# A change to a kernel

A Trainium2 kernel in raw Bass. Each change is traced through the code before it is run; then its result is given, and at the end why.

## The inputs

From the reference program:

~~~python
D_MODEL = 1024
BATCH = 1
SEQ = 512
DEPTH = 1
CHUNK = 64
HEAD_DIM = 64
SWA_Q_HEADS = 8
SWA_KV_HEADS = 2
SWA_WINDOW = 128
WINDOW_CHUNKS = SWA_WINDOW // CHUNK
SWA_BLOCK = 128
FOX_HEADS = 4
SB_HEADS = 4
ATTN_BLOCK = 128
MIX_HEADS = SWA_Q_HEADS + FOX_HEADS + SB_HEADS
MIX_WIDTH = MIX_HEADS * HEAD_DIM
A_Q = SWA_Q_HEADS * HEAD_DIM
A_KV = SWA_KV_HEADS * HEAD_DIM
B_W = FOX_HEADS * HEAD_DIM
C_W = SB_HEADS * HEAD_DIM
IN_SPLITS = (A_Q, A_KV, A_KV, B_W, B_W, B_W, FOX_HEADS, C_W, C_W, C_W)
IN_WIDTH = A_Q + 2 * A_KV + 3 * B_W + FOX_HEADS + 3 * C_W
N_EXPERTS = 32
TOP_K = 4
D_EXPERT = D_MODEL
SWIGLU_LIMIT = 7.0
SWIGLU_ALPHA = 1.702
EXPERT_BLOCK = 256
EPS = 1e-5
kernel_name = "hybrid_chunk_causal_swa_fox_stickbreak_moe"
_drawn_inputs = setup_inputs
def setup_inputs(seed: int = 0) -> dict:
    key = jax.random.key(seed)
    ks = jax.random.split(key, 20)
    nrm = lambda k, shape, s: jax.random.normal(k, shape, jnp.float32) * s
    d = D_MODEL
    return {
        "x": nrm(ks[0], (BATCH, SEQ, d), 1.0),
        "c": nrm(ks[1], (BATCH, d), 1.0),
        "norm1_gain": 1.0 + nrm(ks[2], (DEPTH, d), 0.05),
        "norm2_gain": 1.0 + nrm(ks[3], (DEPTH, d), 0.05),
        "ada_w": nrm(ks[4], (DEPTH, d, 6 * d), 0.5 * d ** -0.5),
        "ada_b": nrm(ks[5], (DEPTH, 6 * d), 0.02),
        "w_in": nrm(ks[6], (DEPTH, d, IN_WIDTH), d ** -0.5),
        "attn_sinks": nrm(ks[7], (DEPTH, SWA_Q_HEADS), 1.0),
        "forget_bias": 1.0 + nrm(ks[8], (DEPTH, FOX_HEADS), 0.5),
        "mix_out_gain": 1.0 + nrm(ks[9], (DEPTH, MIX_WIDTH), 0.05),
        "w_out": nrm(ks[10], (DEPTH, MIX_WIDTH, d), MIX_WIDTH ** -0.5),
        "router_w": nrm(ks[11], (DEPTH, d, N_EXPERTS), d ** -0.5),
        "router_b": nrm(ks[12], (DEPTH, N_EXPERTS), 0.01),
        "expert_w_gate_up": nrm(ks[13], (DEPTH, N_EXPERTS, d, 2 * D_EXPERT), d ** -0.5),
        "expert_b_gate_up": nrm(ks[14], (DEPTH, N_EXPERTS, 2 * D_EXPERT), 0.02),
        "expert_w_down": nrm(ks[15], (DEPTH, N_EXPERTS, D_EXPERT, d), D_EXPERT ** -0.5),
        "expert_b_down": nrm(ks[16], (DEPTH, N_EXPERTS, d), 0.02),
        "final_gain": 1.0 + nrm(ks[17], (d,), 0.05),
    }
def setup_inputs(seed=0):
    import zlib
    import numpy as np
    out = dict(_drawn_inputs(seed))
    spreads = {}
    factors = {'attn_sinks': 64.0,
     'mix_out_gain': 2.738,
     'router_b': 12.698,
     'expert_b_gate_up': 8.0,
     'expert_b_down': 21.518}
    for name, (base, spread) in spreads.items():
        noise = np.random.default_rng([zlib.crc32(name.encode()), seed]).standard_normal(out[name].shape)
        drawn = base * np.exp(spread * noise) if base else spread * noise
        out[name] = __import__('jax').numpy.asarray(drawn.astype(out[name].dtype))
    for name, factor in factors.items():
        out[name] = (out[name] * factor).astype(out[name].dtype)
    return out
~~~

## The kernel

This version passes the check below. Parts that the changes do not touch are left out, as marked.

~~~python
from contextlib import ExitStack
import concourse.bass as bass
from concourse import mybir
F32 = mybir.dt.float32
F32R = mybir.dt.float32r
I32 = mybir.dt.int32
U32 = mybir.dt.uint32
ALU = mybir.AluOpType
ACT = mybir.ActivationFunctionType
AX = mybir.AxisListType
P = 128
SEQ, D = 512, 1024
NT, NK = SEQ // P, D // P
HD = 64
CW = 512
SWA_Q, SWA_KV, FOX, SB = 8, 2, 4, 4
HEADS = SWA_Q + FOX + SB
NE, TOPK = 32, 4
MAX_PASSES = NE + (SEQ * TOPK - NE) // P
NP_TAB = MAX_PASSES + 1
AB = 3
LIMIT, ALPHA, EPS = 7.0, 1.702, 1e-5
NEG = -1e30
QSCALE = HD ** -0.5
SLOTS = 6
KQ = 2
SPLITS = 8
GU_CHUNKS, DN_CHUNKS = 2 * D // CW, D // CW
CHUNKS = GU_CHUNKS + DN_CHUNKS
UPC = NK // KQ
UNITS = CHUNKS * UPC
POOL_Q = 1
USEMS = 8
UTURNS = UNITS // USEMS
LEAD = 2
C_QA, C_KA, C_VA = 0, 512, 640
C_QF, C_KF, C_VF, C_FL = 768, 1024, 1280, 1536
C_QS, C_KS, C_VS = 1540, 1796, 2052
KB = 1024
def build_program(nc, x, c, norm1_gain, norm2_gain, ada_w, ada_b, w_in, attn_sinks, forget_bias,
                  mix_out_gain, w_out, router_w, router_b, w_gu, b_gu, w_dn, b_dn, final_gain, out):
    ctx = ExitStack()
    with ctx:
        base = (nc.sbuf_base + 31) // 32 * 32
        def at(name, shape, dt, offset):
            return nc.alloc_sbuf_tensor_at(name, shape, dt, offset=base + offset)
        ring = at("ring", [P, SLOTS, NK, CW], F32, 0)
        cursor = [96 * KB]
        def small(name, shape, dt):
            size = 4
            for s in shape[1:]:
                size *= s
            t = at(name, shape, dt, cursor[0])
            cursor[0] += (size + 31) // 32 * 32
            return t
        ident = small("ident", [P, P], F32)
        ones = small("ones", [P, P], F32)
        tok_id = small("tok_id", [P, NT], F32)
# ... lines 59 to 61 left out
        etab = small("etab", [P, NP_TAB], F32)
        etab_i = small("etab_i", [P, NP_TAB], I32)
        iota_p = small("iota_p", [P, NP_TAB], F32)
        iota_e = small("iota_e", [P, NE], F32)
# ... lines 66 to 101 left out
        resid = at("resid", [P, NT, D], F32, R3 + 16 * KB)
# ... lines 103 to 135 left out
        top = at("top", [P, NT, 8], F32, R3 + 33 * KB + 640)
        topi = at("topi", [P, NT, 8], U32, R3 + 33 * KB + 768)
        topf = at("topf", [P, NT, TOPK], F32, R3 + 33 * KB + 896)
        hot = at("hot", [P, NT, TOPK, NE], F32, R3 + 34 * KB + 128)
        mask = at("mask", [P, NT, NE], F32, R3 + 36 * KB + 128)
        gates_e = at("gates_e", [P, NT, NE], F32, R3 + 36 * KB + 640)
        gsum = at("gsum", [P, NT, 2], F32, R3 + 37 * KB + 128)
        rest = R2
        hot_w = at("hot_w", [P, NT, TOPK, NE], F32, rest)
        count = at("count", [P, NE], F32, rest + 2 * KB)
        nblk = at("nblk", [P, 2, NE], F32, rest + 2 * KB + 128)
        pend = at("pend", [P, NE], F32, rest + 2 * KB + 384)
        pstart = at("pstart", [P, NE], F32, rest + 2 * KB + 512)
        start = at("start", [P, NE], F32, rest + 2 * KB + 640)
        from_pass = at("from_pass", [P, NE], F32, rest + 2 * KB + 768)
        pcmp = at("pcmp", [P, NP_TAB, NE], F32, rest + 3 * KB + 256)
        gT = at("gT", [NE, NT, P], F32, rest + 9 * KB + 256)
        bdn = at("bdn", [NE, D], F32, R1 + 8 * KB)
        bgu = at("bgu", [P, CW], F32, R1 + 12 * KB)
        mixt = at("mixt", [P, CW], F32, R1 + 14 * KB)
        m = [R0]
        def moe(name, shape, dt):
            size = 4
            for s in shape[1:]:
                size *= s
            t = at(name, shape, dt, m[0])
            m[0] += size
            return t
# ... lines 164 to 173 left out
        x_rows = moe("x_rows", [P, D], F32)
# ... lines 175 to 179 left out
        ids = moe("ids", [P, 8], I32)
# ... lines 181 to 188 left out
        bank = [ctx.enter_context(nc.psum_tensor(f"bank{i}", [P, 512], F32)) for i in range(8)]
        y_dram = nc.dram_tensor("y_slots", [SEQ * TOPK + P, D], F32, kind="Internal").ap()
        h2_dram = nc.dram_tensor("h2_rows", [SEQ, D], F32, kind="Internal").ap()
        res_dram = nc.dram_tensor("residual", [NT, P, D], F32, kind="Internal").ap()
        mod_dram = nc.dram_tensor("mod_row_dram", [1, 4 * D], F32, kind="Internal").ap()
        def sem(name):
            return ctx.enter_context(nc.semaphore(name))
        ring_loaded = [sem(f"ring_loaded{i}") for i in range(SLOTS)]
        (consts, c_in, x_got, gain_got, mod1_bias, small_got, late_got, x_again, bdn_got, bgu_got) = (sem(n) for n in (
            "consts", "c_in", "x_got", "gain_got", "mod1_bias", "small_got", "late_got", "x_again", "bdn_got", "bgu_got"))
        dve_chain, act_chain = sem("dve_chain"), sem("act_chain")
        c_sig, c_ready = sem("c_sig"), sem("c_ready")
        ssq_ready, var_ready, std_ready = sem("ssq_ready"), sem("var_ready"), sem("std_ready")
        ada_done, ada_read = sem("ada_done"), sem("ada_read")
        h_ready, ht_done, ht_read = sem("h_ready"), sem("ht_done"), sem("ht_read")
        proj_done, proj_read = sem("proj_done"), sem("proj_read")
        fz_ready, fl_ready, lfb_ready = sem("fz_ready"), sem("fl_ready"), sem("lfb_ready")
        score_done, score_read, max_ready, exp_ready, swa_ready, tri_ready, sb_read, stick_ready = (sem(n) for n in (
            "score_done", "score_read", "max_ready", "exp_ready", "swa_ready", "tri_ready", "sb_read", "stick_ready"))
        lf_ready, head_gain_got = sem("lf_ready"), sem("head_gain_got")
        acc_ready, sum_done, row_ready, row_stored = (sem(n) for n in ("acc_ready", "sum_done", "row_ready", "row_stored"))
        bias_got = [sem(f"bias_got{i}") for i in range(2)]
        pt_done, pt_read, pv_done, o_read_a, o_read_v = (sem(n) for n in ("pt_done", "pt_read", "pv_done", "o_read_a", "o_read_v"))
        hss_ready, hstd_ready, o_norm, ot_done, ot_read = (sem(n) for n in ("hss_ready", "hstd_ready", "o_norm", "ot_done", "ot_read"))
        mix_done, mix_read, x2_ready = sem("mix_done"), sem("mix_read"), sem("x2_ready")
        h2_ready, h2t_done, h2t_read, h2_stored = (sem(n) for n in ("h2_ready", "h2t_done", "h2t_read", "h2_stored"))
        router_done, gate_z, gate_e, gates_ready, mask_ready, rank_done, tables_ready = (sem(n) for n in (
            "router_done", "gate_z", "gate_e", "gates_ready", "mask_ready", "rank_done", "tables_ready"))
        bdn_ready = sem("bdn_ready")
        gt_done, gt_read, gb_done, gb_read, resid_ready, res_stored, bgu_ready = (sem(n) for n in (
            "gt_done", "gt_read", "gb_done", "gb_read", "resid_ready", "res_stored", "bgu_ready"))
        split_hi = [sem(f"split_hi{i}") for i in range(USEMS)]
        split_lo = [sem(f"split_lo{i}") for i in range(USEMS)]
        unit_used = [sem(f"unit_used{i}") for i in range(USEMS)]
        pick_step, pick_ready, pick_e_ready = sem("pick_step"), sem("pick_ready"), sem("pick_e_ready")
        ids_done, ids_ready, x_rows_got, xt_done, xt_hi_ready, xt_lo_ready = (sem(n) for n in (
            "ids_done", "ids_ready", "x_rows_got", "xt_done", "xt_hi_ready", "xt_lo_ready"))
# ... lines 226 to 243 left out
        PROJ = [(0, "T", t * P, qaT[:, t, :], QSCALE) for t in range(4)]
# ... lines 245 to 249 left out
        SWA_JOBS = len(PROJ)
# ... lines 251 to 253 left out
        SB_JOBS = len(PROJ)
        PROJ += [(3, "V", (0, 256 + FOX, [n * P]), (vf[:, n, :], flog[:, n, :]), 1.0) for n in range(NT)]
        GATE_JOBS = len(PROJ)
# ... lines 257 to 263 left out
        JOBS_OF = {}
        for j in range(SWA_JOBS, len(PROJ)):
            JOBS_OF.setdefault(j - SWA_JOBS, []).append(j)
        def ada_chunk(i):
            return [(0, CW, ada_v[:, :, i * CW:(i + 1) * CW])]
        STREAM = [(ada_chunk(i), ada_done, i + 1) for i in range(4)]
# ... lines 270 to 290 left out
        def slot_at(g):
            return g % RING0
# ... lines 293 to 298 left out
        EXPERT_SLOTS = [slot_at(G0), slot_at(G0 + 1), slot_at(G0 + 2), SLOTS - 1, slot_at(G0 + 3), slot_at(G0 + 4)]
        EXPERT_FREE = [STREAM[G0 - RING0 + i][1:] for i in range(3)] + [None] + [STREAM[G0 - RING0 + i][1:] for i in (3, 4)]
        def slot_of(ch):
            return EXPERT_SLOTS[ch]
        ADA_STEPS = [(m, k) for m in range(len(ada2_chunk)) for k in range(NK)]
        STEPS_TO = [min(min(3 * (j + 1), 24) + 4 * max(0, j - 9), len(ADA_STEPS)) for j in range(len(PROJ))]
        def ada_chunks_over(j):
            return STEPS_TO[j] // NK if j >= 0 else 0
        load0 = [loads[slot_of(ch)] + 1 for ch in range(CHUNKS)]
        def expert_chunk(e, ch):
            src, n = (w_gu, ch) if ch < GU_CHUNKS else (w_dn, ch - GU_CHUNKS)
            return src[0, bass.ds(e, 1)].rearrange("a (k p) n -> p (a k) n", p=P)[:, :, n * CW:(n + 1) * CW]
        ATT = [("swa", ch, 0) for ch in range(SEQ // HD)]
        SB0 = len(ATT)
        ATT += [("sb", n, h) for n in range(NT) for h in range(SB)]
        FOX0 = len(ATT)
        ATT += [("fox", n, h) for n in range(NT) for h in range(FOX)]
        NU = len(ATT)
        PT2 = SB0 + 10
        N_CONST = 19
        def turns(eng, p):
            return [eng.snap(p * UTURNS + (i + 1)) for i in range(UTURNS + 1)]
        def pt_bank(u):
            return bank[2] if u < PT2 else bank[2 + u % 2]
        block = ctx.enter_context(nc.Block())
        @block.sync
        def _(sp):
            for g, (parts, _, _) in enumerate(STREAM):
                s = slot_at(g)
                if g >= RING0:
                    sp.wait_ge(STREAM[g - RING0][1], STREAM[g - RING0][2])
# ... lines 330 to 356 left out
        def _(pool):
# ... lines 358 to 365 left out
            for t, cols, base_v, cm, step, keep, fill in (
                    (ident, P, 0, 1, -1, ALU.not_equal, 1.0),
                    (tri_incl, SEQ, 0, -1, 1, ALU.is_ge, 0.0),
                    (tri_strict, P, -1, -1, 1, ALU.is_ge, 0.0),
                    (low_strict, P, -1, 1, -1, ALU.is_ge, 0.0),
                    (causal_add, P, 0, 1, -1, ALU.is_ge, NEG)):
                g.affine_select(out=t[:, 0:cols], in_=t[:, 0:cols], pattern=[[step, cols]], compare_op=keep,
                                fill=fill, base=base_v, channel_multiplier=cm).then_inc(consts, 1)
            pool.wait_ge(consts, 11)
            for h in range(2):
                g.iota(alibi[64 * h:64 * h + 64, 3, :], [[-1, P]], base=HD, channel_multiplier=1,
                       allow_small_or_imprecise_dtypes=True).then_inc(consts, 1)
                pool.wait_ge(consts, 12 + h)
            g.iota(tok_id[:], [[P, NT]], base=0, channel_multiplier=1,
                   allow_small_or_imprecise_dtypes=True).then_inc(consts, 1)
            g.iota(slot_iota[:], [[1, P]], base=0, channel_multiplier=0,
                   allow_small_or_imprecise_dtypes=True).then_inc(consts, 1)
            for h in range(4):
                pool.wait_ge(consts, 15 + h)
                g.iota(expert_of_row[32 * h:32 * h + 32, :], [[0, P]], base=0, channel_multiplier=1,
                       allow_small_or_imprecise_dtypes=True).then_inc(consts, 1)
            pool.wait_ge(consts, N_CONST)
            for m in range(len(ada2_chunk)):
                if m >= 2:
                    pool.wait_ge(row_ready, m - 1)
                    pool.dma_start(mod_dram[:, (m - 2) * CW:(m - 1) * CW], mod_row[:, m % 2]).then_inc(row_stored, 16)
                    pool.wait_ge(row_stored, 16 * (m - 1))
                elif m == 0:
                    pool.wait_ge(ht_done, 2 * NT)
                pool.dma_start(mod_row[:, m % 2], ada_b[:, (4 + m) * CW:(5 + m) * CW]).then_inc(bias_got[m % 2], 16)
            for m in range(len(ada2_chunk) - 2, len(ada2_chunk)):
                pool.wait_ge(row_ready, m + 1)
                pool.dma_start(mod_dram[:, m * CW:(m + 1) * CW], mod_row[:, m % 2]).then_inc(row_stored, 16)
            g.iota(iota_e[:], [[1, NE]], base=0, channel_multiplier=0,
                   allow_small_or_imprecise_dtypes=True).then_inc(consts, 1)
            g.iota(iota_p[:], [[1, NP_TAB]], base=0, channel_multiplier=0,
                   allow_small_or_imprecise_dtypes=True).then_inc(consts, 1)
            def fetch_tokens():
                g.indirect_dma_start(
                    out=x_rows[:], out_offset=None, in_=h2_dram, in_offset=bass.IndirectOffsetOnAxis(ap=ids[:, 0:1], axis=0),
                    bounds_check=SEQ - 1, oob_is_err=True).then_inc(x_rows_got, 16)
            def split_low(j):
                ch, q = divmod(j, UPC)
                g.tensor_tensor(w_lo[:, j % SPLITS], ring[:, slot_of(ch), KQ * q:KQ * q + KQ, :],
                                w_hi[:, j % SPLITS].bitcast(F32), ALU.subtract).then_inc(split_lo[j % USEMS], 1)
            pool.wait_ge(h2_stored, 16 * NT)
            pool.wait_ge(ids_ready, 1)
            fetch_tokens()
            pool.wait_ge(tables_ready, 1)
            for ch in range(LEAD):
                pool.wait_ge(split_hi[ch * UPC + POOL_Q], 1)
                split_low(ch * UPC + POOL_Q)
            n_passes = pool.value_load(passes_i[0:1, 0:1], min_val=NE, max_val=MAX_PASSES)
            pool.wait_ge(resid_ready, 2 * NT)
            pool.dma_start(gate2_row[:], mod_dram[:, 3 * D:4 * D].broadcast_to([P, D])).then_inc(y_stored, 16)
            pool.wait_ge(y_stored, 16)
            with pool.Fori(0, n_passes) as p:
                p1, p2 = pool.snap(p + 1), pool.snap(p + 2)
                nth = [pool.snap(p * GU_CHUNKS + (ch + 1)) for ch in range(GU_CHUNKS)]
# ... lines 425 to 428 left out
                for step in range(1, CHUNKS + 1):
                    ch = step - 1
                    if ch < GU_CHUNKS:
# ... lines 432 to 436 left out
                        if ch == 1:
                            pool.wait_ge(xt_done, p1)
                            pool.wait_ge(ids_ready, p2)
                        g.tensor_tensor(act_out[:, ch % 2], lin[:, ch % 2], sig[:, ch % 2], ALU.mult).then_inc(act_ready[ch], 1)
                        if ch == 1:
# ... lines 442 to 445 left out
                for hf in range(DN_CHUNKS):
                    pool.wait_ge(y_ready[hf], p2)
                    cs = slice(hf * CW, (hf + 1) * CW)
                    g.tensor_tensor(y_row[:, cs], y_row[:, cs], gate2_row[:, cs], ALU.mult).then_inc(y_scaled, 1)
                pool.wait_ge(y_scaled, scaled)
                pool.dma_start(y_at, y_row[:]).then_inc(y_stored, 16)
            pool.wait_ge(experts_over, 1)
            for n in range(NT):
                for k in range(TOPK):
                    g.indirect_dma_start(
                        out=ring[:, n].rearrange("p a b -> p (a b)")[:, k * D:(k + 1) * D], out_offset=None,
                        in_=y_dram[0:SEQ * TOPK, :], in_offset=bass.IndirectOffsetOnAxis(ap=my_slot_i[:, n, k:k + 1], axis=0),
                        bounds_check=SEQ * TOPK - 1, oob_is_err=True).then_inc(y_got[n], 16)
        @block.scalar
        def _(sc):
            a = nc.scalar
            chain = [0]
            def link(ins):
                chain[0] += 1
                ins.then_inc(act_chain, 1)
                sc.wait_ge(act_chain, chain[0])
            sc.dma_start(c_col[:, 0, :], c.rearrange("a (k p) -> p (a k)", p=P), allow_slow_non_contiguous=True).then_inc(c_in, 16)
            xv = x[0].rearrange("(n p) d -> p n d", p=P)
            sc.dma_start(neg_sink[0:64, :], attn_sinks[:, 0:4].broadcast_to([64, 4])).then_inc(small_got, 16)
            sc.dma_start(neg_sink[64:128, :], attn_sinks[:, 4:8].broadcast_to([64, 4])).then_inc(small_got, 16)
            sc.dma_start(fbias[:], forget_bias.broadcast_to([P, FOX])).then_inc(small_got, 16)
            sc.dma_start(x_in[:], xv).then_inc(x_got, 16)
            sc.dma_start(mod1[:], ada_b[:, 0:2 * D].broadcast_to([P, 2 * D])).then_inc(mod1_bias, 16)
            sc.dma_start(gain[:], norm1_gain.broadcast_to([P, D])).then_inc(gain_got, 16)
            sc.dma_start(head_gain[:], mix_out_gain.rearrange("a (k p) -> p (a k)", p=P), allow_slow_non_contiguous=True).then_inc(head_gain_got, 16)
            sc.wait_ge(c_in, 16)
            a.activation(c_col[:, 1, :], c_col[:, 0, :], ACT.Sigmoid).then_inc(c_sig, 1)
# ... lines 478 to 489 left out
            def softplus():
                sc.wait_ge(fz_ready, 1)
                link(a.activation(fwork[:], flog[:], ACT.Abs))
                link(a.activation(fwork[:], fwork[:], ACT.Exp, scale=-1.0))
                a.activation(fwork[:], fwork[:], ACT.Ln, bias=1.0).then_inc(fl_ready, 1)
            def transposed(u):
                kind, n, _ = ATT[u]
                rows = HD if (kind, n) == ("swa", 0) else P
                cols = SEQ if kind == "swa" else (n + 1) * P
                sc.wait_ge(pt_done, u + 1)
                if u >= AB:
                    sc.wait_ge(pv_done, u - AB + 1)
                a.copy(probT[0:rows, u % AB, 0:cols], pt_bank(u)[0:rows, 0:cols]).then_inc(pt_read, 1)
            def outputs(u):
                kind, n, h = ATT[u]
                if kind == "swa" and n % 2 == 1:
                    sc.wait_ge(pv_done, u + 1)
                    a.copy(o[:, n // 2, 0:512], bank[4 + (n // 2) % 2][:]).then_inc(o_read_a, 1)
                if kind == "sb" and h == SB - 1:
                    sc.wait_ge(pv_done, u + 1)
                    a.copy(o[:, n, 768:1024], bank[4 + n % 2][:, 0:256]).then_inc(o_read_a, 1)
# ... lines 511 to 547 left out
            sc.wait_ge(row_stored, 16 * len(ada2_chunk))
            sc.dma_start(mod2[:], mod_dram.broadcast_to([P, 4 * D])).then_inc(late_got, 16)
            sc.dma_start(rw[:], router_w[0].rearrange("(k p) e -> p k e", p=P)).then_inc(late_got, 16)
            sc.dma_start(rb[:], router_b.broadcast_to([P, NE])).then_inc(late_got, 16)
            sc.dma_start(gain2[:], norm2_gain.broadcast_to([P, D])).then_inc(late_got, 16)
            sc.dma_start(resid[:], xv).then_inc(x_again, 16)
            sc.dma_start(bdn[:], b_dn[0]).then_inc(bdn_got, 16)
            for n in range(4):
                sc.dma_start(bgu[32 * n:32 * n + 32, :], b_gu[0, :, n * CW:(n + 1) * CW]).then_inc(bgu_got, 16)
            def h2_out(n):
                sc.wait_ge(h2_ready, n + 1)
                sc.dma_start(h2_dram[n * P:(n + 1) * P, :], h2_row[:, n]).then_inc(h2_stored, 16)
                for half in range(2):
                    sc.wait_ge(h2t_done, 2 * n + half + 1)
                    a.copy(h2T[:, 4 * half:4 * half + 4, n * P:(n + 1) * P],
                           bank[4 + 2 * (n % 2) + half][:].rearrange("p (k t) -> p k t", k=4)).then_inc(h2t_read, 1)
# ... lines 564 to 576 left out
            def split_high(j):
                ch, q = divmod(j, UPC)
                a.copy(w_hi[:, j % SPLITS], ring[:, slot_of(ch), KQ * q:KQ * q + KQ, :]).then_inc(split_hi[j % USEMS], 1)
            def tokens_high(value):
                sc.wait_ge(xt_done, value)
                a.copy(xT_hi[:, 0:4], bank[6][:].rearrange("p (k t) -> p k t", k=4))
                a.copy(xT_hi[:, 4:8], bank[7][:].rearrange("p (k t) -> p k t", k=4)).then_inc(xt_hi_ready, 1)
            def act_high(ch, p1, p2):
                sc.wait_ge(at_done[ch], p2 if ch >= 2 else p1)
                half = bank[4 + ch % 2][:, 0:256].rearrange("p (k t) -> p k t", k=2)
                a.copy(aT_hi[:, 2 * ch:2 * ch + 2], half).then_inc(at_hi_ready[ch], 1)
# ... lines 588 to 650 left out
        def _(ve):
            v = nc.vector
            chain = [0]
            def link(ins):
                chain[0] += 1
                ins.then_inc(dve_chain, 1)
                ve.wait_ge(dve_chain, chain[0])
            def wide(ap, n, m):
                return ap.unsqueeze(2).broadcast_to([P, n, m])
# ... lines 660 to 703 left out
            def ada_row(m):
                ve.wait_ge(sum_done, m + 1)
                ve.wait_ge(bias_got[m % 2], 16 * (m // 2 + 1))
                v.tensor_tensor(mod_row[:, m % 2], bank[3][0:1, :], mod_row[:, m % 2], ALU.add).then_inc(row_ready, 1)
            def project(j):
                i, kind, cols, dst, scale = PROJ[j]
                src = bank[6 + j % 2]
                if kind == "cum_col":
                    ve.wait_ge(fl_ready, 1)
                    v.scalar_tensor_tensor(flog[:], flog[:], 0.0, fwork[:], ALU.min, ALU.subtract).then_inc(lf_ready, 1)
                    ve.wait_ge(lf_ready, 1)
                    for h in range(2):
# ... lines 716 to 723 left out
                elif kind == "T":
                    v.tensor_scalar(dst, src[:], scale, None, ALU.mult).then_inc(proj_read, 1)
                elif i == 3:
                    link(v.tensor_copy(dst[1], src[:, 256:256 + FOX]))
# ... lines 728 to 732 left out
                if j == GATE_JOBS - 1:
                    ve.wait_ge(proj_read, j + 1)
                    v.tensor_tensor(flog[:], flog[:], fbias[:].unsqueeze(1).broadcast_to([P, NT, FOX]), ALU.add).then_inc(fz_ready, 1)
                for m in range(ada_chunks_over(j - 3), ada_chunks_over(j - 2)):
                    ada_row(m)
                for m, k in ADA_STEPS[STEPS_TO[j - 1] if j else 0:STEPS_TO[j]]:
                    ada_step(m, k)
            def repeat_head(h):
                v.tensor_copy(lfb[:, h % 2], wide(flog[:, :, h], NT, P)).then_inc(lfb_ready, 1)
            for j in range(SWA_JOBS):
                project(j)
            ve.wait_ge(proj_read, SWA_JOBS)
            def swa_normalize(u):
                n, b = ATT[u][1], u % AB
                first = HD if n == 0 else 0
                ve.wait_ge(exp_ready, 5 * (u + 1))
                link(v.tensor_tensor(lrow[:, n, :], lrow[:, n, :], sinkd[:, n, :], ALU.add))
                link(v.reciprocal(lrow[:, n, :], lrow[:, n, :]))
                if u >= AB:
                    ve.wait_ge(pt_done, u - AB + 1)
                v.tensor_tensor(prob[:, b].rearrange("p (t j) -> p t j", t=4)[:, :, first:],
                                soft[:, b].rearrange("p (t j) -> p t j", t=4)[:, :, first:],
                                wide(lrow[:, n, :], 4, P - first), ALU.mult).then_inc(swa_ready, 1)
            def fox_outputs(u):
                kind, n, h = ATT[u]
                if kind == "fox" and h == FOX - 1:
                    ve.wait_ge(pv_done, u + 1)
                    link(v.reciprocal(lfox[:, n, :], lfox[:, n, :]))
                    v.tensor_tensor(o[:, n, 512:768].rearrange("p (h d) -> p h d", h=FOX),
                                    bank[4 + n % 2][:, 0:256].rearrange("p (h d) -> p h d", h=FOX),
                                    wide(lfox[:, n, :], FOX, HD), ALU.mult).then_inc(o_read_v, 1)
                    ve.wait_ge(o_read_a, NT + n + 1)
                    ve.wait_ge(o_read_v, n + 1)
# ... lines 766 to 768 left out
            for u, (kind, n, h) in enumerate(ATT):
                b, cols = u % AB, (n + 1) * P
                diag = slice(n * P, (n + 1) * P)
                if kind == "swa":
# ... lines 773 to 779 left out
                    link(v.scalar_tensor_tensor(mrow[:, u, :], mtmp[:], -1.0, neg_sink[:], ALU.mult, ALU.min))
                    v.tensor_tensor(sinkd[:, n, :], mrow[:, u, :], neg_sink[:], ALU.subtract).then_inc(max_ready, 1)
                elif kind == "fox":
                    ve.wait_ge(score_done, u + 1)
# ... lines 784 to 787 left out
                    v.scalar_tensor_tensor(score[:, b, 0:cols], bank[u % 2][:, 0:cols], cumf_col[:, n, h:h + 1],
                                           cumf_row[:, h, 0:cols], ALU.add, ALU.subtract).then_inc(score_read, 1)
                    ve.wait_ge(score_read, u + 1)
                    link(v.tensor_tensor(score[:, b, diag], score[:, b, diag], causal_add[:], ALU.add))
                    link(v.tensor_reduce(mtmp[:, 0:1], score[:, b, 0:cols], AX.X, ALU.max))
                    v.tensor_scalar(mrow[:, u, 0:1], mtmp[:, 0:1], -1.0, None, ALU.mult).then_inc(max_ready, 1)
                else:
                    ve.wait_ge(sb_read, u - SB0 + 1)
# ... lines 796 to 815 left out
            for n in range(NT):
                on = o[:, n].rearrange("p (h d) -> p h d", h=HEADS)
                v.tensor_tensor(on, on, wide(hss[:, n, :], HEADS, HD), ALU.mult).then_inc(o_norm, 1)
            ve.wait_ge(head_gain_got, 16)
            for n in range(NT):
                for half in range(2):
                    ve.wait_ge(ot_done, 2 * n + half + 1)
                    v.tensor_tensor(oT[:, 4 * half:4 * half + 4, n * P:(n + 1) * P],
                                    bank[4 + 2 * (n % 2) + half][:].rearrange("p (k t) -> p k t", k=4),
                                    wide(head_gain[:, 4 * half:4 * half + 4], 4, P), ALU.mult).then_inc(ot_read, 1)
            ve.wait_ge(late_got, 64)
            gate1, shift2, scale2, gate2 = (mod2[:, i * D:(i + 1) * D] for i in range(4))
            link(v.scalar_tensor_tensor(scale2, scale2, 1.0, gain2[:], ALU.add, ALU.mult))
            ve.wait_ge(x_again, 16)
            for n in range(NT):
                for half in range(2):
                    cs = slice(half * CW, (half + 1) * CW)
                    ve.wait_ge(mix_done, 2 * n + half + 1)
                    v.tensor_tensor(mixt[:], bank[(2 * n + half) % 4][:], gate1[:, cs], ALU.mult).then_inc(mix_read, 1)
                    ve.wait_ge(mix_read, 2 * n + half + 1)
                    add = v.tensor_tensor(resid[:, n, cs], resid[:, n, cs], mixt[:], ALU.add)
# ... lines 837 to 839 left out
                        link(add)
                ve.wait_ge(ssq_ready, NT + n + 1)
                v.tensor_scalar(ssq[:, 4 + n:5 + n], ssq[:, n:n + 1], 1.0 / D, EPS, ALU.mult, ALU.add).then_inc(var_ready, 1)
                ve.wait_ge(std_ready, 2 + n)
                link(v.reciprocal(rstd[:, n:n + 1], rstd[:, n:n + 1]))
                link(v.scalar_tensor_tensor(h2_row[:, n], resid[:, n], rstd[:, n:n + 1], scale2, ALU.mult, ALU.mult))
                v.tensor_tensor(h2_row[:, n], h2_row[:, n], shift2, ALU.add).then_inc(h2_ready, 1)
            def make_pick(dest_col):
                v.tensor_tensor(pick[:], pass_slots[:].unsqueeze(1).broadcast_to([P, NT, P]),
                                dest_col.broadcast_to([P, NT, P]), ALU.is_equal).then_inc(pick_ready, 1)
            def token_ids(value):
                ve.wait_ge(ids_done, value)
                v.tensor_copy(ids[:, 0:1], bank[7][:, 0:1]).then_inc(ids_ready, 1)
            ve.wait_ge(bgu_got, 64)
            odd = bgu[:].rearrange("p (f two) -> p f two", two=2)[:, :, 1]
            link(v.tensor_scalar(odd, odd, 1.0, None, ALU.add))
            link(v.tensor_copy(bgu_hi[:], bgu[:]))
            v.tensor_tensor(bgu_lo[:], bgu[:], bgu_hi[:].bitcast(F32), ALU.subtract).then_inc(bgu_ready, 1)
            ve.wait_ge(bdn_got, 16)
            v.tensor_tensor(bdn[:], bdn[:], gate2[0:NE, :], ALU.mult).then_inc(bdn_ready, 1)
            ve.wait_ge(router_done, 1)
            link(v.tensor_tensor(logit[:], bank[0][:, 0:NT * NE].rearrange("p (n e) -> p n e", n=NT),
                                 rb[:].unsqueeze(1).broadcast_to([P, NT, NE]), ALU.add))
            for n in range(NT):
                link(v.max(top[:, n, :], logit[:, n, :]))
                link(v.max_index(topi[:, n, :], top[:, n, :], logit[:, n, :]))
            link(v.tensor_copy(topf[:], topi[:, :, 0:TOPK]))
            v.tensor_tensor(gate[:], top[:, :, 0:TOPK], top[:, :, 0:1].broadcast_to([P, NT, TOPK]), ALU.subtract).then_inc(gate_z, 1)
            ve.wait_ge(consts, N_CONST + 2)
            for n in range(NT):
                link(v.tensor_tensor(hot[:, n], iota_e[:].unsqueeze(1).broadcast_to([P, TOPK, NE]), wide(topf[:, n, :], TOPK, NE), ALU.is_equal))
            v.tensor_reduce(mask[:], hot[:].rearrange("p n k e -> p n e k"), AX.X, ALU.add).then_inc(mask_ready, 1)
            ve.wait_ge(gate_e, 1)
            link(v.tensor_reduce(gsum[:, :, 0], gate[:], AX.X, ALU.add))
            link(v.reciprocal(gsum[:, :, 1], gsum[:, :, 0]))
            link(v.tensor_tensor(gate[:], gate[:], gsum[:, :, 1:2].broadcast_to([P, NT, TOPK]), ALU.mult))
            for n in range(NT):
                link(v.tensor_tensor(hot_w[:, n], hot[:, n], wide(gate[:, n, :], TOPK, NE), ALU.mult))
            v.tensor_reduce(gates_e[:], hot_w[:].rearrange("p n k e -> p n e k"), AX.X, ALU.add).then_inc(gates_ready, 1)
            ve.wait_ge(rank_done, 1)
            link(v.tensor_copy(count[:], bank[2][:, 0:NE]))
            link(v.tensor_scalar(nblk[:, 0, :], count[:], float(P), 1.0, ALU.is_gt, ALU.add))
            link(v.scalar_tensor_tensor(nblk[:, 1, :], count[:], 2.0 * P, nblk[:, 0, :], ALU.is_gt, ALU.add))
            link(v.scalar_tensor_tensor(nblk[:, 0, :], count[:], 3.0 * P, nblk[:, 1, :], ALU.is_gt, ALU.add))
            link(v.tensor_tensor_scan(pend[:], ones[:, 0:NE], nblk[:, 0, :], 0.0, ALU.mult, ALU.add))
            link(v.tensor_tensor(pstart[:], pend[:], nblk[:, 0, :], ALU.subtract))
            link(v.tensor_tensor_scan(start[:], ones[:, 0:NE], count[:], 0.0, ALU.mult, ALU.add))
            link(v.tensor_tensor(start[:], start[:], count[:], ALU.subtract))
            link(v.tensor_tensor(dest[:], start[:].unsqueeze(1).broadcast_to([P, NT, NE]),
                                 bank[1][:, 0:NT * NE].rearrange("p (n e) -> p n e", n=NT), ALU.add))
            link(v.scalar_tensor_tensor(dest[:], dest[:], 1.0, mask[:], ALU.add, ALU.mult))
            link(v.tensor_scalar(dest[:], dest[:], -1.0, None, ALU.add))
            link(v.tensor_copy(pass_slots[:], slot_iota[:]))
            make_pick(dest[:, :, 0:1])
            ve.wait_ge(gt_done, 1)
            v.tensor_copy(gT[:].rearrange("e n t -> e (n t)"), bank[3][0:NE, :]).then_inc(gt_read, 1)
            for n in range(NT):
                link(v.tensor_tensor(hot_w[:, n], hot[:, n], dest[:, n, :].unsqueeze(1).broadcast_to([P, TOPK, NE]), ALU.mult))
            link(v.tensor_reduce(my_slot[:], hot_w[:], AX.X, ALU.add))
            token_ids(1)
            link(v.tensor_copy(my_slot_i[:], my_slot[:]))
            link(v.tensor_tensor(pcmp[:], pend[:].unsqueeze(1).broadcast_to([P, NP_TAB, NE]), wide(iota_p[:], NP_TAB, NE), ALU.is_le))
            link(v.tensor_reduce(etab[:], pcmp[:], AX.X, ALU.add))
            link(v.tensor_scalar(etab[:], etab[:], float(NE - 1), None, ALU.min))
            link(v.tensor_copy(etab_i[:], etab[:]))
            link(v.scalar_tensor_tensor(from_pass[:], pstart[:], -float(P), start[:], ALU.mult, ALU.add))
            link(v.tensor_tensor(pcmp[:], iota_e[:].unsqueeze(1).broadcast_to([P, NP_TAB, NE]), wide(etab[:], NP_TAB, NE), ALU.is_equal))
            link(v.tensor_tensor(pcmp[:], pcmp[:], from_pass[:].unsqueeze(1).broadcast_to([P, NP_TAB, NE]), ALU.mult))
            link(v.tensor_reduce(ybase[:], pcmp[:], AX.X, ALU.add))
            link(v.scalar_tensor_tensor(ybase[:], iota_p[:], float(P), ybase[:], ALU.mult, ALU.add))
            link(v.tensor_copy(ybase_i[:], ybase[:]))
            v.tensor_copy(passes_i[:], pend[:, NE - 1:NE]).then_inc(tables_ready, 1)
            for n in range(NT):
                for half in range(2):
                    i = 2 * n + half
                    cs = slice(half * CW, (half + 1) * CW)
                    ve.wait_ge(gb_done, i + 1)
                    v.tensor_tensor(resid[:, n, cs], resid[:, n, cs], bank[i % 6][:], ALU.add).then_inc(resid_ready, 1)
            def split_low(j):
                ch, q = divmod(j, UPC)
                v.tensor_tensor(w_lo[:, j % SPLITS], ring[:, slot_of(ch), KQ * q:KQ * q + KQ, :],
                                w_hi[:, j % SPLITS].bitcast(F32), ALU.subtract).then_inc(split_lo[j % USEMS], 1)
            def tokens_low(value):
                ve.wait_ge(xt_hi_ready, value)
                for half in range(2):
                    low = v.tensor_tensor(xT_lo[:, 4 * half:4 * half + 4], bank[6 + half][:].rearrange("p (k t) -> p k t", k=4),
                                          xT_hi[:, 4 * half:4 * half + 4].bitcast(F32), ALU.subtract)
                low.then_inc(xt_lo_ready, 1)
            def act_low(ch, p1):
                ve.wait_ge(at_hi_ready[ch], p1)
                half = bank[4 + ch % 2][:, 0:256].rearrange("p (k t) -> p k t", k=2)
                v.tensor_tensor(aT_lo[:, 2 * ch:2 * ch + 2], half, aT_hi[:, 2 * ch:2 * ch + 2].bitcast(F32),
                                ALU.subtract).then_inc(at_lo_ready[ch], 1)
            n_passes = ve.value_load(passes_i[0:1, 0:1], min_val=NE, max_val=MAX_PASSES)
            ve.sem_inc(lin_ready[2], 1)
# ... lines 935 to 939 left out
            for ch in (2, 3):
                ve.sem_inc(at_lo_ready[ch], 1)
            v.tensor_scalar(pick_e[:], expert_of_row[:], 0.0, None, ALU.is_equal).then_inc(pick_e_ready, 1)
            tokens_low(1)
            for j in range(LEAD * UPC):
# ... lines 945 to 948 left out
            with ve.Fori(0, n_passes) as p:
# ... lines 950 to 952 left out
                ve.wait_ge(ids_done, p1)
                v.tensor_scalar(pass_slots[:], slot_iota[:], ybase[:, bass.ds(p1, 1)], None, ALU.add).then_inc(pick_step, 1)
                ve.wait_ge(pick_step, p1)
                make_pick(dest[:, :, bass.ds(e_next, 1)])
                for ch in range(1, CHUNKS + 1):
                    cc = (ch + LEAD - 1) % CHUNKS
                    if ch <= GU_CHUNKS:
# ... lines 960 to 962 left out
                        ve.wait_ge(act_ready[(c0 + 2) % 4], p1)
                        v.tensor_scalar(glu[:, c0 % 2], gu[:, :, 0], LIMIT, None, ALU.min).then_inc(glu_ready, 1)
                        v.tensor_scalar(lin[:, c0 % 2], gu[:, :, 1], 1.0 - LIMIT, 1.0 + LIMIT, ALU.max, ALU.min).then_inc(lin_ready[c0], 1)
                    for q in range(UPC):
# ... lines 967 to 976 left out
                    if ch == GU_CHUNKS:
                        v.tensor_scalar(pick_e[:], expert_of_row[:], etab[:, bass.ds(p1, 1)], None, ALU.is_equal).then_inc(pick_e_ready, 1)
            ve.wait_ge(fin_got, 32)
            def final_norm(n):
                ve.wait_ge(fin_ss, n + 1)
                v.tensor_scalar(ssq[:, 4 + n:5 + n], ssq[:, n:n + 1], 1.0 / D, EPS, ALU.mult, ALU.add).then_inc(fin_var, 1)
                ve.wait_ge(fin_std, n + 1)
                link(v.reciprocal(rstd[:, n:n + 1], rstd[:, n:n + 1]))
                v.scalar_tensor_tensor(acc[:, n], acc[:, n], rstd[:, n:n + 1], gain_f[:], ALU.mult, ALU.mult).then_inc(fin_ready, 1)
# ... lines 986 to 997 left out
        def _(pe):
            t = nc.tensor
            def ada(g, i):
                pe.wait_ge(ring_loaded[slot_at(g)], ring_value[g])
                for k in range(NK):
                    mm = t.matmul(bank[i][:], c_rep[:, k, :], ring[:, slot_at(g), k, :], start=(k == 0), stop=(k == NK - 1))
                mm.then_inc(ada_done, 1)
# ... lines 1005 to 1018 left out
            def ada_sum(m):
                pe.wait_ge(acc_ready, m + 1)
                if m >= 1:
                    pe.wait_ge(row_ready, m)
                t.matmul(bank[3][0:1, :], ones[:, 0:1], ada_acc[:, m % 2], start=True, stop=True).then_inc(sum_done, 1)
            def project(j):
                i, kind, cols, dst, scale = PROJ[j]
# ... lines 1026 to 1156 left out
            def h2_transposed(n):
                pe.wait_ge(h2_ready, n + 1)
                for half in range(2):
                    if n >= 2:
                        pe.wait_ge(h2t_read, 2 * (n - 2) + half + 1)
                    for k in range(4):
                        kk = 4 * half + k
                        mm = t.transpose(bank[4 + 2 * (n % 2) + half][:, k * P:(k + 1) * P], h2_row[:, n, kk * P:(kk + 1) * P], ident[:])
                    mm.then_inc(h2t_done, 1)
            def router(n):
                pe.wait_ge(h2t_read, 2 * n + 2)
                if n == 0:
                    pe.wait_ge(mix_read, 2 * NT - 3)
                for k in range(NK):
                    mm = t.matmul(bank[0][:, n * NE:(n + 1) * NE], h2T[:, k, n * P:(n + 1) * P], rw[:, k, :],
                                  start=(k == 0), stop=(k == NK - 1))
                if n == NT - 1:
                    mm.then_inc(router_done, 1)
# ... lines 1175 to 1201 left out
            for n in range(NT):
                mm = t.transpose(bank[3][0:NE, n * P:(n + 1) * P], gates_e[:, n, :], ident[:])
            mm.then_inc(gt_done, 1)
            def token_numbers():
                for n in range(NT):
                    mm = t.matmul(bank[7][:, 0:1], pick[:, n, :], tok_id[:, n:n + 1], start=(n == 0), stop=(n == NT - 1))
                mm.then_inc(ids_done, 1)
            def transpose_tokens():
                for k in range(NK):
                    mm = t.transpose(bank[6 + k // 4][:, (k % 4) * P:(k % 4 + 1) * P], x_rows[:, k * P:(k + 1) * P], ident[:])
                mm.then_inc(xt_done, 1)
            def unit(dst, hi, lo, j, turn, first):
                pe.wait_ge(split_lo[j % USEMS], turn[j // USEMS])
                ch, q = divmod(j, UPC)
                for kk in range(KQ):
                    k = KQ * q + kk
                    w1, w2 = w_hi[:, j % SPLITS, kk, :], w_lo[:, j % SPLITS, kk, :]
                    t.matmul(dst[:], hi[:, k, :], w1, start=(first and k == 0), stop=False)
                    t.matmul(dst[:], hi[:, k, :], w2, start=False, stop=False)
                    mm = t.matmul(dst[:], lo[:, k, :], w1, start=False, stop=(k == NK - 1))
                mm.then_inc(unit_used[j % USEMS], 1)
            def act_transpose(ch, value):
                pe.wait_ge(act_ready[ch], value)
                pe.wait_ge(at_lo_ready[(ch + 2) % 4], pass_value[0])
                for m in range(2):
                    mm = t.transpose(bank[4 + ch % 2][:, m * P:(m + 1) * P],
                                     act_out[:, ch % 2, m * P:(m + 1) * P], ident[:])
                mm.then_inc(at_done[ch], 1)
            for ch in (2, 3):
                pe.sem_inc(at_done[ch], 1)
            pe.wait_ge(pick_ready, 1)
            token_numbers()
            def gated_bias(i):
                n, half = divmod(i, 2)
                if i >= 6:
                    pe.wait_ge(resid_ready, i - 5)
                t.matmul(bank[i % 6][:], gT[:, n, :], bdn[:, half * CW:(half + 1) * CW], start=True, stop=True).then_inc(gb_done, 1)
            pe.wait_ge(gt_read, 1)
            pe.wait_ge(bdn_ready, 1)
            for i in range(6):
                gated_bias(i)
            pe.wait_ge(ids_ready, 1)
            pe.wait_ge(x_rows_got, 16)
            transpose_tokens()
            pe.wait_ge(bgu_ready, 1)
            for i in range(6, 2 * NT):
                gated_bias(i)
            pe.wait_ge(resid_ready, 2 * NT)
            n_passes = pe.value_load(passes_i[0:1, 0:1], min_val=NE, max_val=MAX_PASSES)
            pass_value = [None]
            with pe.Fori(0, n_passes) as p:
                p1, p2 = pe.snap(p + 1), pe.snap(p + 2)
# ... lines 1254 to 1258 left out
                for ch in range(GU_CHUNKS):
# ... lines 1260 to 1264 left out
                    for q in range(UPC):
# ... lines 1266 to 1268 left out
                        if ch == 0 and q == 3:
                            pe.wait_ge(pick_ready, p2)
                            token_numbers()
                for hf in range(DN_CHUNKS):
                    pe.wait_ge(y_ready[hf], p1)
                    for q in range(UPC):
# ... lines 1275 to 1279 left out
                        if hf == 0 and q == 3:
                            pe.wait_ge(ids_ready, p2)
                            pe.wait_ge(x_rows_got, rows_got)
                            transpose_tokens()
_INS = ['x', 'c', 'norm1_gain', 'norm2_gain', 'ada_w', 'ada_b', 'w_in', 'attn_sinks', 'forget_bias', 'mix_out_gain',
        'w_out', 'router_w', 'router_b', 'expert_w_gate_up', 'expert_b_gate_up', 'expert_w_down', 'expert_b_down',
        'final_gain']
def kernel(**inputs):
# ... lines 1288 to 1293 left out
    for name in _INS:
        a = _np.ascontiguousarray(inputs[name])
        arrays[f"in_{name}_dram"] = a
        args.append(nc.dram_tensor(f"in_{name}_dram", a.shape, _mybir.dt.from_np(a.dtype), kind="ExternalInput").ap())
    args.append(nc.dram_tensor("out_0_dram", (1, SEQ, D), _mybir.dt.float32, kind="ExternalOutput").ap())
# ... lines 1299 to 1302 left out
~~~

## The check

Each version is built for the chip and then run in the instruction-level simulator with its race detector on. The run must end, and the outputs must be finite and agree with the reference within bounds. A version can fail by a data race, a semaphore race, a deadlock, NaN or inf, wrong values, a read of memory that it has not written, or a refusal by the build. The simulator fills memory that was never written with NaN and refuses most reads of bytes that still belong to an earlier tile.

## Change 1, to the kernel above

~~~diff
--- before.py
+++ after.py
@@ -18,6 +18,7 @@
 NE, TOPK = 32, 4
 MAX_PASSES = NE + (SEQ * TOPK - NE) // P
 NP_TAB = MAX_PASSES + 1
+NO_TOKEN = 1 << 20
 AB = 3
 LIMIT, ALPHA, EPS = 7.0, 1.702, 1e-5
 NEG = -1e30
@@ -145,7 +146,6 @@
         count = at("count", [P, NE], F32, rest + 2 * KB)
         nblk = at("nblk", [P, 2, NE], F32, rest + 2 * KB + 128)
         pend = at("pend", [P, NE], F32, rest + 2 * KB + 384)
-        pstart = at("pstart", [P, NE], F32, rest + 2 * KB + 512)
         start = at("start", [P, NE], F32, rest + 2 * KB + 640)
         from_pass = at("from_pass", [P, NE], F32, rest + 2 * KB + 768)
         pcmp = at("pcmp", [P, NP_TAB, NE], F32, rest + 3 * KB + 256)
@@ -205,6 +205,7 @@
         fz_ready, fl_ready, lfb_ready = sem("fz_ready"), sem("fl_ready"), sem("lfb_ready")
         score_done, score_read, max_ready, exp_ready, swa_ready, tri_ready, sb_read, stick_ready = (sem(n) for n in (
             "score_done", "score_read", "max_ready", "exp_ready", "swa_ready", "tri_ready", "sb_read", "stick_ready"))
+        x_cleared = sem("x_cleared")
         lf_ready, head_gain_got = sem("lf_ready"), sem("head_gain_got")
         acc_ready, sum_done, row_ready, row_stored = (sem(n) for n in ("acc_ready", "sum_done", "row_ready", "row_stored"))
         bias_got = [sem(f"bias_got{i}") for i in range(2)]
@@ -314,6 +315,7 @@
         FOX0 = len(ATT)
         ATT += [("fox", n, h) for n in range(NT) for h in range(FOX)]
         NU = len(ATT)
+        GB_BANKS = (4, 5, 0, 2, 3, 1)
         PT2 = SB0 + 10
         N_CONST = 19
         def turns(eng, p):
@@ -376,7 +378,7 @@
                 g.iota(alibi[64 * h:64 * h + 64, 3, :], [[-1, P]], base=HD, channel_multiplier=1,
                        allow_small_or_imprecise_dtypes=True).then_inc(consts, 1)
                 pool.wait_ge(consts, 12 + h)
-            g.iota(tok_id[:], [[P, NT]], base=0, channel_multiplier=1,
+            g.iota(tok_id[:], [[P, NT]], base=-NO_TOKEN, channel_multiplier=1,
                    allow_small_or_imprecise_dtypes=True).then_inc(consts, 1)
             g.iota(slot_iota[:], [[1, P]], base=0, channel_multiplier=0,
                    allow_small_or_imprecise_dtypes=True).then_inc(consts, 1)
@@ -403,12 +405,15 @@
             def fetch_tokens():
                 g.indirect_dma_start(
                     out=x_rows[:], out_offset=None, in_=h2_dram, in_offset=bass.IndirectOffsetOnAxis(ap=ids[:, 0:1], axis=0),
-                    bounds_check=SEQ - 1, oob_is_err=True).then_inc(x_rows_got, 16)
+                    bounds_check=SEQ - 1, oob_is_err=False).then_inc(x_rows_got, 16)
             def split_low(j):
                 ch, q = divmod(j, UPC)
                 g.tensor_tensor(w_lo[:, j % SPLITS], ring[:, slot_of(ch), KQ * q:KQ * q + KQ, :],
                                 w_hi[:, j % SPLITS].bitcast(F32), ALU.subtract).then_inc(split_lo[j % USEMS], 1)
             pool.wait_ge(h2_stored, 16 * NT)
+            pool.wait_ge(h2_ready, NT)
+            g.memset(x_rows[:], 0.0).then_inc(x_cleared, 1)
+            pool.wait_ge(x_cleared, 1)
             pool.wait_ge(ids_ready, 1)
             fetch_tokens()
             pool.wait_ge(tables_ready, 1)
@@ -849,7 +854,7 @@
                                 dest_col.broadcast_to([P, NT, P]), ALU.is_equal).then_inc(pick_ready, 1)
             def token_ids(value):
                 ve.wait_ge(ids_done, value)
-                v.tensor_copy(ids[:, 0:1], bank[7][:, 0:1]).then_inc(ids_ready, 1)
+                v.tensor_scalar(ids[:, 0:1], bank[7][:, 0:1], float(NO_TOKEN), None, ALU.add).then_inc(ids_ready, 1)
             ve.wait_ge(bgu_got, 64)
             odd = bgu[:].rearrange("p (f two) -> p f two", two=2)[:, :, 1]
             link(v.tensor_scalar(odd, odd, 1.0, None, ALU.add))
@@ -878,11 +883,12 @@
             v.tensor_reduce(gates_e[:], hot_w[:].rearrange("p n k e -> p n e k"), AX.X, ALU.add).then_inc(gates_ready, 1)
             ve.wait_ge(rank_done, 1)
             link(v.tensor_copy(count[:], bank[2][:, 0:NE]))
+            ve.wait_ge(gt_done, 1)
+            v.tensor_copy(gT[:].rearrange("e n t -> e (n t)"), bank[3][0:NE, :]).then_inc(gt_read, 1)
             link(v.tensor_scalar(nblk[:, 0, :], count[:], float(P), 1.0, ALU.is_gt, ALU.add))
             link(v.scalar_tensor_tensor(nblk[:, 1, :], count[:], 2.0 * P, nblk[:, 0, :], ALU.is_gt, ALU.add))
             link(v.scalar_tensor_tensor(nblk[:, 0, :], count[:], 3.0 * P, nblk[:, 1, :], ALU.is_gt, ALU.add))
             link(v.tensor_tensor_scan(pend[:], ones[:, 0:NE], nblk[:, 0, :], 0.0, ALU.mult, ALU.add))
-            link(v.tensor_tensor(pstart[:], pend[:], nblk[:, 0, :], ALU.subtract))
             link(v.tensor_tensor_scan(start[:], ones[:, 0:NE], count[:], 0.0, ALU.mult, ALU.add))
             link(v.tensor_tensor(start[:], start[:], count[:], ALU.subtract))
             link(v.tensor_tensor(dest[:], start[:].unsqueeze(1).broadcast_to([P, NT, NE]),
@@ -891,8 +897,6 @@
             link(v.tensor_scalar(dest[:], dest[:], -1.0, None, ALU.add))
             link(v.tensor_copy(pass_slots[:], slot_iota[:]))
             make_pick(dest[:, :, 0:1])
-            ve.wait_ge(gt_done, 1)
-            v.tensor_copy(gT[:].rearrange("e n t -> e (n t)"), bank[3][0:NE, :]).then_inc(gt_read, 1)
             for n in range(NT):
                 link(v.tensor_tensor(hot_w[:, n], hot[:, n], dest[:, n, :].unsqueeze(1).broadcast_to([P, TOPK, NE]), ALU.mult))
             link(v.tensor_reduce(my_slot[:], hot_w[:], AX.X, ALU.add))
@@ -902,8 +906,7 @@
             link(v.tensor_reduce(etab[:], pcmp[:], AX.X, ALU.add))
             link(v.tensor_scalar(etab[:], etab[:], float(NE - 1), None, ALU.min))
             link(v.tensor_copy(etab_i[:], etab[:]))
-            link(v.scalar_tensor_tensor(from_pass[:], pstart[:], -float(P), start[:], ALU.mult, ALU.add))
-            link(v.tensor_tensor(pcmp[:], iota_e[:].unsqueeze(1).broadcast_to([P, NP_TAB, NE]), wide(etab[:], NP_TAB, NE), ALU.is_equal))
+            link(v.scalar_tensor_tensor(from_pass[:], nblk[:, 0, :], -float(P), count[:], ALU.mult, ALU.add))
             link(v.tensor_tensor(pcmp[:], pcmp[:], from_pass[:].unsqueeze(1).broadcast_to([P, NP_TAB, NE]), ALU.mult))
             link(v.tensor_reduce(ybase[:], pcmp[:], AX.X, ALU.add))
             link(v.scalar_tensor_tensor(ybase[:], iota_p[:], float(P), ybase[:], ALU.mult, ALU.add))
@@ -914,7 +917,7 @@
                     i = 2 * n + half
                     cs = slice(half * CW, (half + 1) * CW)
                     ve.wait_ge(gb_done, i + 1)
-                    v.tensor_tensor(resid[:, n, cs], resid[:, n, cs], bank[i % 6][:], ALU.add).then_inc(resid_ready, 1)
+                    v.tensor_tensor(resid[:, n, cs], resid[:, n, cs], bank[GB_BANKS[i % 6]][:], ALU.add).then_inc(resid_ready, 1)
             def split_low(j):
                 ch, q = divmod(j, UPC)
                 v.tensor_tensor(w_lo[:, j % SPLITS], ring[:, slot_of(ch), KQ * q:KQ * q + KQ, :],
@@ -1229,16 +1232,18 @@
                 mm.then_inc(at_done[ch], 1)
             for ch in (2, 3):
                 pe.sem_inc(at_done[ch], 1)
-            pe.wait_ge(pick_ready, 1)
-            token_numbers()
             def gated_bias(i):
                 n, half = divmod(i, 2)
                 if i >= 6:
                     pe.wait_ge(resid_ready, i - 5)
-                t.matmul(bank[i % 6][:], gT[:, n, :], bdn[:, half * CW:(half + 1) * CW], start=True, stop=True).then_inc(gb_done, 1)
+                t.matmul(bank[GB_BANKS[i % 6]][:], gT[:, n, :], bdn[:, half * CW:(half + 1) * CW], start=True, stop=True).then_inc(gb_done, 1)
             pe.wait_ge(gt_read, 1)
             pe.wait_ge(bdn_ready, 1)
-            for i in range(6):
+            for i in range(3):
+                gated_bias(i)
+            pe.wait_ge(pick_ready, 1)
+            token_numbers()
+            for i in range(3, 6):
                 gated_bias(i)
             pe.wait_ge(ids_ready, 1)
             pe.wait_ge(x_rows_got, 16)
~~~

### Trace

1. The diff, in order.
 - `NO_TOKEN = 1 << 20` is new, the table `pstart` goes, semaphore `x_cleared` is new, and `GB_BANKS = (4, 5, 0, 2, 3, 1)` is new.
 - `tok_id` iota base becomes -1048576.
 - `fetch_tokens` takes `oob_is_err=False`.
 - The Pool waits `h2_ready` at NT, memsets `x_rows`, and waits `x_cleared`.
 - `token_ids` adds 1048576 while moving bank 7 to `ids`.
 - The `gT` copy and its `gt_done` wait move up to just after `count`.
 - `from_pass` becomes count - 128·nblk, and the `is_equal` rewrite of `pcmp` goes.
 - `gated_bias` and its DVE reader use `GB_BANKS`. Three biases now precede `token_numbers`.

2. Do the token numbers stay exact? `tok_id[q, n]` is 128n + q - 1048576, from -1048576 to -1048065. Every magnitude is at most 2^20, inside the 24-bit exact range of fp32. `token_numbers` sums four products with `start=(n == 0)` on `bank[7][:, 0:1]`. A filled slot matches one token, because a chosen entry of `dest` holds a unique slot in its expert's column and an unchosen one holds -1. The sum is token - 1048576, and the DVE adds 1048576 back. An empty slot sums to 0 and gives 1048576. `pick`'s dtype is in a left-out line; `tok_id` is F32. The add takes one PSUM input and writes SBUF I32, the same kind of operand as the copy it replaces.

3. What does an empty slot fetch? Its id exceeds `bounds_check=SEQ - 1` = 511, and errors are off, so the row is skipped. On the first fetch `x_rows` would then hold whatever was there before. `g.memset(x_rows[:], 0.0)` covers all 128 × 1024 words, and `pool.wait_ge(x_cleared, 1)` precedes the fetch, so those rows read as zero. In later passes a skipped row keeps an earlier pass's finite row. PE transposes it only after `x_rows_got`, so no unwritten byte is met.

4. Do stale rows reach an output? Matmul rows are independent per token slot. If an expert has 70 tokens, rows 70 to 127 of its pass land at y slots beyond its end. These belong to the next expert, whose later pass rewrites them, or to the 128-row pad of `y_dram`. `my_slot` names only true slots, so the final gather reads rows with a real token. Stores follow each other on the Pool; the waits inside the loop are partly in left-out lines and not in the diff.

5. The memset now runs before `ids_ready`, which used to gate the first write of `x_rows`. Could an earlier tenant of those bytes still be read? The memset follows `h2_stored` at 64 and `h2_ready` at 4. `h2_ready` at 4 closes the DVE's reads of `resid`, `scale2` and `shift2` in that loop, and `h2_stored` closes the DMA reads of `h2_row`. PE's last transpose of `h2_row` and the router's reads of `h2T` and `rw` are not closed by those two. Whether any of them shares bytes with `x_rows` depends on R0 and on offsets in left-out lines. No printed line shows an overlap, so this stays a residual risk.

6. Is the new `from_pass` the same table? After `is_le`, `pcmp[p, e]` is 1 where pend[e] <= p, that is, for every expert finished before pass p. The sum of (count - 128·nblk) over those is start[e'] - 128·pstart[e'] for the current expert e', which the old `is_equal` selected. With counts 70, 130, 40: nblk 1, 2, 1 and pend 1, 3, 4.
 - p = 0: sum 0, base 0.
 - p = 1: 70 - 128 = -58, base 70.
 - p = 2: the same sum, base 198.
 - p = 3: -58 + 130 - 256 = -184, base 200 = 70 + 130.
 An expert with count 0 has nblk 1 and contributes -128, which is right. At p = n_passes the base is 2048, where the next pick finds no slot.

7. `etab` is reduced from `pcmp` before the in-place multiply, and `link` orders each step. `count` and `nblk[:, 0, :]` are not rewritten after their last producers. `pstart` has no remaining printed reader. `pcmp` has 48·32·4 = 6144 bytes, from rest + 3 KB + 256 to rest + 9 KB + 256, where `gT` begins. The two tables touch without overlap, so moving `gT` ahead of `pcmp` loses nothing.

8. Does the moved wait block? `gt_done` needs PE to finish the `gates_e` transposes. `gates_ready` is incremented by the DVE before its `rank_done` wait, so no cycle forms there. The printed lines between the two positions give PE nothing it needs for `gt_done`.

9. Bank by bank.
 - i = 0 and 1 write banks 4 and 5. Their ACT readers raised `h2t_read`, and PE's router waited for it up to 8.
 - i = 2 writes bank 0, whose logit read was linked long before `gt_read`.
 - The DVE may still read `bank[1]` for `dest` then. That is a different bank, and the Trainium skill's PSUM page puts collisions per bank and quadrant.
 - i = 3 writes bank 2, read by the linked `count` copy.
 - i = 4 writes bank 3, read by the copy that raises `gt_read`.
 - i = 5 writes bank 1. Its reader is linked before `make_pick`, and PE waits `pick_ready` first.

10. The second trip: i = 6 and 7 return to banks 4 and 5 after `resid_ready` 1 and 2, the reads of i = 0 and 1. The DVE reader uses the same `GB_BANKS[i % 6]`. Loop use of banks 4 and 5 follows `pe.wait_ge(resid_ready, 2 * NT)`. `transpose_tokens` uses banks 6 and 7 after `ids_ready` has closed the bank 7 read.

11. New cycle? PE at `pick_ready` needs `make_pick`, which waits for nothing from the biases. The DVE at `ids_done` needs `token_numbers`, which follows only biases 0 to 2, and those need no `resid_ready`. The Pool's memset waits on earlier work alone. None appears.

12. Weighing: table arithmetic, bank order and semaphore counts close. The riskiest access is the earlier memset of `x_rows`, held by `pool.wait_ge(h2_stored, 16 * NT)` and `pool.wait_ge(h2_ready, NT)`. A race there would need an overlap no printed line shows. The forecast is a pass, with a data race as the main alternative.

Verdict before the run: it passes the check (chance of passing: 77 in 100).

### Result

The version passed the check.

## Why change 1 passed

A near version failed with a data race:

~~~text
PsumBankConflict: PSUM bank conflict (core 0): DVE READ(bank1) and the earlier PE WRITE(bank1) both use PSUM bank 1, partitions 0-31, and nothing orders them: the earlier instruction is PE instruction #854 and engine DVE is only synchronized with PE instructions through #852.
Prior Instruction I-3506 :  PE Matmult out=[dt.float32@bank1_set:[[512, 128], [1, 512]]] in=[dt.float32@bdn_139_set+512:[[1024, 32], [1, 512]], dt.float32@gT_138_set:[[512, 32], [1, 128]]] start_tensor_calc=True stop_tensor_calc=True tile_size=(32, 128) tile_position=(0, 0)  update:S[gb_done]++1
[cut]
~~~

From that version to this one:

~~~diff
--- before.py
+++ after.py
@@ -147,5 +147,4 @@
         nblk = at("nblk", [P, 2, NE], F32, rest + 2 * KB + 128)
         pend = at("pend", [P, NE], F32, rest + 2 * KB + 384)
-        pstart = at("pstart", [P, NE], F32, rest + 2 * KB + 512)
         start = at("start", [P, NE], F32, rest + 2 * KB + 640)
         from_pass = at("from_pass", [P, NE], F32, rest + 2 * KB + 768)
@@ -317,4 +316,5 @@
         ATT += [("fox", n, h) for n in range(NT) for h in range(FOX)]
         NU = len(ATT)
+        GB_BANKS = (4, 5, 0, 2, 3, 1)
         PT2 = SB0 + 10
         N_CONST = 19
@@ -890,5 +890,4 @@
             link(v.scalar_tensor_tensor(nblk[:, 0, :], count[:], 3.0 * P, nblk[:, 1, :], ALU.is_gt, ALU.add))
             link(v.tensor_tensor_scan(pend[:], ones[:, 0:NE], nblk[:, 0, :], 0.0, ALU.mult, ALU.add))
-            link(v.tensor_tensor(pstart[:], pend[:], nblk[:, 0, :], ALU.subtract))
             link(v.tensor_tensor_scan(start[:], ones[:, 0:NE], count[:], 0.0, ALU.mult, ALU.add))
             link(v.tensor_tensor(start[:], start[:], count[:], ALU.subtract))
@@ -919,5 +918,5 @@
                     cs = slice(half * CW, (half + 1) * CW)
                     ve.wait_ge(gb_done, i + 1)
-                    v.tensor_tensor(resid[:, n, cs], resid[:, n, cs], bank[i % 6][:], ALU.add).then_inc(resid_ready, 1)
+                    v.tensor_tensor(resid[:, n, cs], resid[:, n, cs], bank[GB_BANKS[i % 6]][:], ALU.add).then_inc(resid_ready, 1)
             def split_low(j):
                 ch, q = divmod(j, UPC)
@@ -1238,5 +1237,5 @@
                 if i >= 6:
                     pe.wait_ge(resid_ready, i - 5)
-                t.matmul(bank[i % 6][:], gT[:, n, :], bdn[:, half * CW:(half + 1) * CW], start=True, stop=True).then_inc(gb_done, 1)
+                t.matmul(bank[GB_BANKS[i % 6]][:], gT[:, n, :], bdn[:, half * CW:(half + 1) * CW], start=True, stop=True).then_inc(gb_done, 1)
             pe.wait_ge(gt_read, 1)
             pe.wait_ge(bdn_ready, 1)
~~~

The change most easily breaks at PSUM bank 1. The `gT` copy now comes before the DVE reads `bank[1][:, 0:NT * NE]` into `dest`, so `gt_read` no longer tells PE that this read is over. Three biases also run on `gt_read` and `bdn_ready` alone, ahead of `pe.wait_ge(pick_ready, 1)`.

The near version used `bank[i % 6]`. Its bias i = 1 wrote bank 1 in that window. The message fits: a PE Matmult on `gT` and `bdn+512` (n = 0, half = 1) with output bank1, against a DVE READ of bank1 that nothing orders. The DVE instruction is not named; it is likely the `dest` add, because the `resid` reader of i = 1 waits for `gb_done` at 2.

`GB_BANKS = (4, 5, 0, 2, 3, 1)` gives the early biases banks 4, 5 and 0, whose earlier reads are closed. Bank 1 goes to i = 5, after `pick_ready`. `make_pick` raises that after the linked `dest` add. The `resid` reader takes the same map.

The original kernel was safe with `i % 6`: its `gT` copy followed `make_pick`, and PE waited for `pick_ready` before any bias. The PSUM skill page gives the rule: two engines must not touch one bank and quadrant together. The message reports that conflict.

On a chip. No chip run of this version is shown, and a pass in the simulator leaves that open.

The trace in hindsight. The forecast was right. Step 9 decided it: bank 1 may still be read for `dest` during the early biases, and i = 5 reaches it only after `pick_ready`.

Step 4 is false in "These belong to the next expert": counts 70, 5, 40 put rows 70 to 127 over slots 70–74 of the next expert, 75–114 of the one after, and beyond. Later passes still rewrite them, so its conclusion stands.

Step 12 named the `x_rows` memset as riskiest, while the near run failed at bank 1. Step 5 rested on left-out offsets; the pass shows that the simulator flagged no race there, and no more. Steps 2, 4 and 8 also touched left-out lines.

To carry over. When a copy that signals another engine is moved ahead of a PSUM read, list which banks that engine may write on the signal alone, and check that each bank's last read precedes it or another wait.
